# A change to a kernel

A Trainium2 kernel in raw Bass. Each change is traced through the code before it is run; then its result is given, and at the end why.

## The inputs

From the reference program:

~~~python
D_MODEL = 1024
BATCH = 1
SEQ = 256
DEPTH = 1
N_META = 16
EPS = 1e-6
BLOCK = 128
D_RNN = D_MODEL
RG_BLOCKS = 8
RG_BS = D_RNN // RG_BLOCKS
CONV_W = 4
RG_C = 8.0
MLA_HEADS = 16
Q_LORA = 384
KV_LORA = 256
QK_NOPE = 64
QK_ROPE = 32
V_DIM = 64
ROPE_BASE = 10000.0
PEER_HEADS = 8
PEER_NKEYS = 128
PEER_EXPERTS = PEER_NKEYS * PEER_NKEYS
PEER_QDIM = 256
PEER_TOPK = 16
IN_SIZES = (D_RNN, D_RNN, Q_LORA, KV_LORA, QK_ROPE, D_MODEL, D_MODEL)
IN_SPLITS = tuple(int(s) for s in np.cumsum(IN_SIZES)[:-1])
D_IN = int(sum(IN_SIZES))
DEPTH_2 = 2
N_A_LAYERS = DEPTH_2 // 2
N_B_LAYERS = DEPTH_2 - N_A_LAYERS
HEAD_DIM = 64
SB_HEADS = D_MODEL // HEAD_DIM
SWA_Q_HEADS = D_MODEL // HEAD_DIM
SWA_KV_HEADS = 4
SWA_GROUP = SWA_Q_HEADS // SWA_KV_HEADS
WINDOW = 128
Q_BLOCK = 128
D_FF = 2816
ROPE_THETA = 10000.0
RMS_EPS = 1e-6
FFN_RES_SCALE = 0.5
_drawn_inputs = setup_inputs
def setup_inputs(seed=0):
    out = dict(first_inputs(seed))
    for name, value in second_inputs(seed + 1).items():
        if name != "x":
            out[name + "_2"] = value
    return out
def setup_inputs(seed=0):
    import zlib
    import numpy as np
    out = dict(_drawn_inputs(seed))
    spreads = {}
    factors = {'norm1_g': 3.878,
     'rg_ba': 8.0,
     'rg_bx': 7.241,
     'q_norm_g': 7.607,
     'kv_norm_g': 7.747,
     'final_g': 4.714,
     'ffn1_norm_2': 4.788,
     'mix_norm_2': 3.901,
     'ffn2_norm_2': 5.967,
     'kv_norm_2': 8.0,
     'swa_sinks_2': 53.056,
     'final_norm_2': 8.289}
    for name, (base, spread) in spreads.items():
        noise = np.random.default_rng([zlib.crc32(name.encode()), seed]).standard_normal(out[name].shape)
        drawn = base * np.exp(spread * noise) if base else spread * noise
        out[name] = __import__('jax').numpy.asarray(drawn.astype(out[name].dtype))
    for name, factor in factors.items():
        out[name] = (out[name] * factor).astype(out[name].dtype)
    return out
~~~

## The kernel

This version passes the check below. Parts that the changes do not touch are left out, as marked.

~~~python
import numpy as np
import concourse.bass as bass
from concourse import mybir
from contextlib import ExitStack
F32 = mybir.dt.float32
F32R = mybir.dt.float32r
U32 = mybir.dt.uint32
ALU = mybir.AluOpType
ACT = mybir.ActivationFunctionType
AX = mybir.AxisListType
P = 128
D = 1024
C = D // P
# ... lines 14 to 23 left out
PH, NKEY, TOPK = 8, 128, 16
TAB = 1281
RAW = 4
# ... lines 27 to 31 left out
def ring_order():
    stages = [("xr", 4, TILE, 4), ("gates", 1, TILE, 8), ("lat", 3, TILE, 3), ("gr", 4, TILE, 4),
              ("uq", 4, 12 * P, 8), ("uk", 1, TILE, 4), ("uv", 1, TILE, 3),
              ("mix", 16, TILE, 16), ("out1", 4, TILE, 0), ("pq", PH, TILE, 0)]
    def ffn(f):
        return [(f"ffi{f}", NF, TILE, NF), (f"ffo{f}", 2 * C, FH * P, 0)]
    stages += ffn(0) + [("qk", 8, TILE, 8), ("sbv", 4, TILE, 2), ("sbo", 4, TILE, 0)]
# ... lines 39 to 42 left out
    for name, blocks, cols, pairs in stages:
# ... lines 44 to 49 left out
        n += 0 if pairs or name == "pq" else C
    return first, width, pair, res, count, order, part, pairs_of
FIRST, WIDTH, PAIR, RES, BLOCKS, ORDER, PART, PAIRS_OF = ring_order()
END = FIRST[ORDER[-1]] + BLOCKS[ORDER[-1]]
# ... lines 54 to 61 left out
AFTER = ("n2", "f0", "mix0", "f1", "kv", "f2", "mix1", "f3")
VECS = [("n1", C), ("cq", 3), ("ckv", 2), ("cw0", C), ("cw1", C), ("cw2", C), ("cw3", C), ("cb", C), ("ba", C),
        ("bx", C), ("lam", C), ("n2", C), ("final1", C), ("f0", C), ("f1", C), ("f2", C), ("f3", C), ("mix0", C),
        ("mix1", C), ("kv", C), ("final2", C)]
NV = sum(n for _, n in VECS)
class Chain:
    def __init__(self, eng, sem):
        self.eng, self.sem, self.n, self.off = eng, sem, 0, 0
    def link(self, ins):
        self.n += 1
        ins.then_inc(self.sem, 1)
        self.eng.wait_ge(self.sem, self.n + self.off)
    def loop(self, count, per, body):
        start = self.n
        with self.eng.Fori(0, count) as i:
            self.off = i * per
            body(i)
# ... lines 79 to 85 stand in the diff
            return ctx.enter_context(nc.sbuf_tensor(name, [P, cols], dt))
        def sem(name):
            return ctx.enter_context(nc.semaphore(name))
        raw = [sb(f"raw{s}", TILE) for s in range(RAW)]
        w_hi = [sb(f"w_hi{s}", TILE, F32R) for s in range(2)]
        w_lo = [sb(f"w_lo{s}", TILE, F32R) for s in range(2)]
        xn_hi, xn_lo = sb("xn_hi", C * T, F32R), sb("xn_lo", C * T, F32R)
        op_hi, op_lo = sb("op_hi", 24 * S, F32R), sb("op_lo", 24 * S, F32R)
        h_all = sb("h_all", C * T)
        arena = sb("arena", 11520)
        half = sb("half", C * S)
        tmp = sb("tmp", 1088)
        acc = [sb(f"acc{i}", T) for i in range(2)]
        tables = sb("tables", TAB + 4 * P)
        keys = sb("keys", 2 * NKEY)
        small = sb("small", TOPK + H)
        picks = sb("picks", 4 * 2 * TOPK)
# ... lines 103 to 146 left out
        q_at = [pulled[3][:, 0:512], q_s[1]] + [q_s[n % 2] for n in range(2, PH)]
# ... lines 148 to 189 left out
        h_new = sem("h_new")
# ... lines 191 to 213 left out
        gathered = [sem(f"gathered{s}") for s in range(4)]
        dot_done, diag_done, row_used = sem("dot_done"), sem("diag_done"), sem("row_used")
        y_tok_act, y_tok_dve, y_back = sem("y_tok_act"), sem("y_tok_dve"), sem("y_back")
        peer_h, h_scaled = sem("peer_h"), sem("h_scaled")
# ... lines 218 to 229 left out
        def each(eng, n, body, tail=0, per=RAW, peel=False):
            first = min(RAW, n - tail) if peel else 0
            for k in range(first):
                body(k, 0)
            turns = (n - tail - first) // per
            if turns >= 2:
                with eng.Fori(0, turns) as i:
                    for u in range(first, first + per):
                        body(u, i * (per // RAW) if per > RAW else i)
            else:
                turns = 0
            for k in range(first + per * turns, n):
                body(k, 0)
        block = ctx.enter_context(nc.Block())
        @block.sync
        def _(sp):
            sp.dma_start(h_t[:, :, :], w["x_t"]).then_inc(x_in, 16)
            sp.dma_start(tables[:, TAB:], w["squares"]).then_inc(first_in, 16)
            sp.dma_start(vecs[:, :], w["vecs"]).then_inc(first_in, 16)
            def load(name):
# ... lines 250 to 262 stand in the diff
                    sp.dma_start(keys[:, :], w["keys"]).then_inc(const_in, 16)
                    sp.dma_start(small[:, :], w["small"]).then_inc(const_in, 16)
# ... lines 265 to 271 stand in the diff
        def _(pool):
            chain = Chain(pool, pool_step)
            pool.memset(eps[:, :], EPS).then_inc(pads, 1)
            pool.memset(xrp[:, :, 0:3], 0.0).then_inc(pads, 1)
            pool.wait_ge(pads, 2)
            for part in ckvn:
                pool.memset(part[:, :, T:TP].bitcast(F32), 0.0).then_inc(pads, 1)
            pool.wait_ge(first_in, 32)
            tap = arena[:, 8800:8800 + T]
            for k in range(2):
                c, y = 2 * k + 1, xc[:, 2 * k + 1, :]
                pool.wait_ge(dve_read, PAIR["xr"] + k + 1)
                chain.link(nc.gpsimd.tensor_scalar(y, xrp[:, c, 0:T], vec("cw0", c), vec("cb", c), ALU.mult, ALU.add))
                for t in (1, 2, 3):
                    chain.link(nc.gpsimd.tensor_scalar(tap, xrp[:, c, t:t + T], vec(f"cw{t}", c), None, ALU.mult))
                    ins = nc.gpsimd.tensor_tensor(y, y, tap, ALU.add)
                    ins.then_inc(conv_pool, 1) if t == 3 else chain.link(ins)
# ... lines 289 to 302 left out
            for n in range(2 * PH):
                pool.wait_ge(expert_in, n + 1)
                for s in range(TOPK):
                    q = TOPK * n + s
                    if q >= 4:
                        pool.wait_ge(row_used, q - 3)
                    at = TOPK * (n % 2) + s
                    pool.indirect_dma_start(pulled[s % 4], None, w["uv_rows"],
                                            bass.IndirectOffsetOnAxis(expert[n // 2 % 2][:, at:at + 1], 0))\
                        .then_inc(gathered[s % 4], 16)
        @block.tensor
        def _(pe):
# ... lines 315 to 329 left out
            def pair_stage(name, x, n=T, norm=None, after=None):
                def body(k, i):
# ... lines 332 to 347 left out
                each(pe, BLOCKS[name], body, per=2 * RAW, peel=norm is not None)
# ... lines 349 to 363 left out
            def residual_stage(name, x, ready):
                def body(k, i):
                    b = FIRST[name] + k
                    split_ready(name, k, i)
                    for c in range(2):
                        n = RES[name] + 2 * k + c
                        if n >= 2:
                            pe.wait_ge(h_new, n - 1 + 8 * i)
# ... lines 372 to 377 left out
                each(pe, BLOCKS[name], body, per=2 * RAW)
# ... lines 379 to 485 left out
            each(pe, BLOCKS["mix"], mix, per=2 * RAW)
            residual_stage("out1", mixed, lambda kk: (mix_lo, kk + 1))
# ... lines 488 to 494 left out
            def query_part(h, n):
                c, kk = n // C, n % C
                if n == 0:
                    split_ready("pq", h, 0)
                    if h >= 2:
                        pe.wait_ge(q_read, h - 1)
                last = mm3(bank[h % 2][:, S * c:S * c + S], tiles(FIRST["pq"] + h, n),
# ... lines 502 to 514 left out
            def add_rows(n, s, i):
                q = 16 * n + s
                pe.wait_ge(diag_done, q + 1 + (0 if isinstance(i, int) else 4 * i))
# ... lines 518 to 532 left out
            for n in range(2 * PH):
                h = n // 2 + 2
                if n % 2 == 0 and h < PH:
                    for s in range(TOPK):
                        query_part(h, s)
                        add_rows(n, s, 0)
                elif n == 1:
                    for s in range(TOPK):
                        if s == 12:
                            key_scores(h)
                        add_rows(n, s, 0)
                else:
                    with pe.Fori(0, 3) as i:
                        for s in range(4):
                            add_rows(n, s, i)
                    if h < PH:
                        key_scores(h)
                    for s in range(12, TOPK):
                        add_rows(n, s, 0)
            for t in range(2):
                pe.wait_ge(y_tok_act, t + 1)
                pe.wait_ge(y_tok_dve, t + 1)
                for c in range(C):
                    last = nc.tensor.transpose(bank[c // 2][:, S * (c % 2) + P * t:S * (c % 2) + P * t + P],
                                               y_tok[:, t, P * c:P * c + P], ident)
# ... lines 558 to 565 stand in the diff
                    name = f"ffo{f}"
                    c, part = k // 2, k % 2
                    n = RES[name] + c
                    split_ready(name, k, i)
                    if part == 0:
                        pe.wait_ge(h_new, n - 1 + 2 * i)
                    for t in range(FH):
                        kk = FH * part + t
                        if k < 2:
                            pe.wait_ge(in_lo, NF * f + kk + 1)
                        last = mm3(bank[4 + n % 2][:, 0:S], tiles(FIRST[name] + k, t),
                                   (inner[0][:, kk, :], inner[1][:, kk, :]), kk == 0, kk == NF - 1)
                    last.then_inc(res_done if part else part_done, 1)
                each(pe, BLOCKS[f"ffo{f}"], down, per=2 * RAW)
            def values_stage(name, blocks, width, per):
                parts = width // 512 or 1
                cols = min(width, 512)
                for k in range(blocks):
                    split_ready(name, k, 0)
                    b = FIRST[name] + k
                    for t in range(2):
                        for hf in range(parts):
                            r, c = (PAIR[name] + t, hf) if parts == 2 else (PAIR[name], t)
                            if k == 0:
                                (odd_free if c else even_free)(r)
                            for kk in range(per):
                                ci = per * k + kk
                                at = width * kk + 512 * hf
                                last = mm3(bank[2 * (r % 2) + c][:, 0:cols],
                                           (xq[0][:, ci, P * t:P * t + P], xq[1][:, ci, P * t:P * t + P]),
                                           (w_hi[b % 2][:, at:at + cols], w_lo[b % 2][:, at:at + cols]),
                                           ci == 0, ci == C - 1)
                            if k == blocks - 1:
                                last.then_inc(odd_done if c else even_done, 1)
# ... lines 600 to 607 stand in the diff
            pe.wait_ge(dve_read, PAIR["sbv"] + 2)
            pe.wait_ge(qk_scaled, 8)
            pe.wait_ge(tables2_in, 16)
            def logits(h):
                base, c = 64 * (h % 2), h // 2
                if h >= 4:
                    pe.wait_ge(z_mask, h - 3)
                rows_ = slice(base, base + 64)
                nc.tensor.matmul(four[h % 4][:, 0:S], qk[rows_, C + c, 0:P], qk[rows_, c, :], start=True, stop=True)
                nc.tensor.matmul(four[h % 4][:, S:S + P], qk[rows_, C + c, P:S], qk[rows_, c, P:S],
                                 start=True, stop=True).then_inc(z_done, 1)
            def suffixes(h):
                pe.wait_ge(sp_done, h + 1)
                if h >= 2:
                    pe.wait_ge(arg_done, h - 1)
                s_, o = sp_t[h % 2], bank[6 + h % 2]
                nc.tensor.matmul(o[:, 0:S], tri, s_[:, 0:S], start=True, stop=False)
# ... lines 625 to 630 left out
                base, o = 64 * (h % 2), bank[h // 2 % 2]
                cols = slice(64 * h, 64 * h + 64)
                nc.tensor.matmul(o[base:base + 64, 0:S], sv[:, 0, cols], wt[h % 2][:, 0:S], start=True, stop=False)
                nc.tensor.matmul(o[base:base + 64, P:S], sv[:, 1, cols], wt[h % 2][:, S:S + P], start=False, stop=True)\
                  .then_inc(sbo_done, 1)
            for h in range(4):
                logits(h)
            for m in range(H // 2):
                suffixes(2 * m)
                suffixes(2 * m + 1)
                for h in (2 * m + 4, 2 * m + 5):
                    if h < H:
                        logits(h)
                if m:
                    sb_values(2 * m - 2)
                    sb_values(2 * m - 1)
# ... lines 647 to 654 stand in the diff
            swiglu(2, "f2")
            def swap_halves_of(k):
                pe.wait_ge(act_read, PAIR["sq"] + k + 1)
                pe.wait_ge(dve_read, PAIR["sq"] + k + 1)
                if k >= 2:
                    pe.wait_ge(q_rot, k - 1)
                for c in range(2):
                    last = nc.tensor.matmul(bank[4 + k % 2][:, S * c:S * c + S], swap, q_sw[:, 2 * k + c, :],
                                            start=True, stop=True)
                last.then_inc(q_swap, 1)
            pair_stage("sq", xq, n=S, norm="mix1", after=lambda k: swap_halves_of(k - 1) if k else None)
            swap_halves_of(3)
            pe.wait_ge(q_rot, 4)
            pe.wait_ge(k_rot, 1)
            def sw_scores(h):
                base, g = 64 * (h % 2), HEAD_AT[h] // 4
# ... lines 671 to 706 left out
        def _(act):
            chain = Chain(act, act_step)
            def round_block(b, cols, i=0):
                act.wait_ge(landed[b % RAW], 16 * (b // RAW + 1) + 16 * i)
                nc.scalar.activation(w_hi[b % 2][:, 0:cols], raw[b % RAW][:, 0:cols], ACT.Copy).then_inc(hi_done, 1)
            def done_of(name, k, i=0):
                if name.startswith("ffo"):
                    n = RES[name] + k // 2
                    return (res_done, n + 1 + 2 * i) if k % 2 else (part_done, PART[name] + k // 2 + 1 + 2 * i)
                if name == "sbv" and k < 3:
                    return part_done, PART[name] + k + 1
                if name == "pq":
                    return q_done, k + 1
                if PAIRS_OF[name] == 0:
                    return res_done, RES[name] + 2 * (k + 1) + 8 * i
                per = max(1, PAIRS_OF[name] // BLOCKS[name])
                if name == "sbv":
                    return odd_done, PAIR[name] + 2
# ... lines 725 to 731 stand in the diff
                    act.wait_ge(*done_of(name, k - 1, i))
                elif b >= 2:
                    prev = ORDER[ORDER.index(name) - 1]
                    act.wait_ge(*done_of(prev, BLOCKS[prev] - 1))
                round_block(b, WIDTH[nxt], i)
            def stage_start(name):
                prev = ORDER[ORDER.index(name) - 1]
                act.wait_ge(*done_of(prev, BLOCKS[prev] - 1))
            def pair_stage(name, body, start=True, tail=0, before=None, after=None, norm=None):
                if start:
                    stage_start(name)
                def step(k, i):
                    round_next(name, k, i)
                    if before:
                        before(k)
                    if norm and k == 0:
# ... lines 748 to 750 left out
                    body(k, i, bank[2 * (r % 2)])
                    if after:
                        after(k)
                each(act, BLOCKS[name], step, tail, peel=norm is not None or name == "ffi2")
            def residual_stage(name, norm=None):
# ... lines 756 to 765 left out
                each(act, BLOCKS[name], step, 1, peel=norm is not None)
# ... lines 767 to 778 left out
            def part(t, at, n, i=0, step=0):
                return t[:, at:at + n] if isinstance(i, int) else t[:, bass.ds(at + step * i, n)]
# ... lines 781 to 919 left out
                turn(1, i)
            copy_pt(H - 1, 0)
            take_o(H // 2 - 1, 0)
            def mix(k, i, ps):
                r = PAIR["mix"] + k
                act.wait_ge(dve_read, r - 1 + 4 * i)
                nc.scalar.activation(sg[k % 2], ps[:, 0:S], ACT.Sigmoid).then_inc(act_read, 1)
            def mix_round(m, i):
                act.wait_ge(mix_f, m + 1 + 2 * i)
                copy(part(op_hi, 2 * C * S + S * m, S, i, 2 * S), xf[1][:, 0:S]).then_inc(mix_hi, 1)
            def step(k, i):
                round_next("mix", k, i)
                if k >= 2 and k % 2 == 0:
                    mix_round(k // 2 - 1, i)
                act.wait_ge(even_done, PAIR["mix"] + k + 1 + 4 * i)
                mix(k, i, bank[2 * ((PAIR["mix"] + k) % 2)])
# ... lines 936 to 943 stand in the diff
                nc.scalar.activation(gw[h % 2][:, 16 * t:16 * t + 16], top["best"], ACT.Exp, bias=top["neg"],
                                     accum_out=top["sum"]).then_inc(top_exp, 1)
            def coefficient(n, s, i):
                q = TOPK * n + s
                i4 = 0 if isinstance(i, int) else 4 * i
                act.wait_ge(dot_done, q + 1 + i4)
                chain.link(nc.scalar.activation(coef[:, s % 4:s % 4 + 1], dots[:, s % 4:s % 4 + 1], ACT.Gelu_apprx_tanh))
                at = TOPK * (n % 2) + s
                g = gw[n // 2 % 2]
                weight = g[:, at:at + 1] if isinstance(i, int) else g[:, bass.ds(at + i4, 1)]
                chain.link(nc.scalar.activation(coef[:, 4 + s % 4:5 + s % 4], coef[:, s % 4:s % 4 + 1], ACT.Copy, scale=weight))
                if q >= 2:
                    act.wait_ge(row_used, q - 1 + i4)
                nc.scalar.activation(diag[s % 2], ident, ACT.Copy, scale=coef[:, 4 + s % 4:5 + s % 4]).then_inc(diag_done, 1)
            round_next("pq", 0)
            norm_root("n2")
            act.wait_ge(h_new, RES["out1"] + C)
# ... lines 961 to 967 left out
            round_next("pq", 1)
            expert_weights(0)
            for n in range(2 * PH):
# ... lines 971 to 974 left out
                        coefficient(n, s, 0)
                if n > 0:
                    chain.loop(2, 8, lambda i: [coefficient(n, s, i) for s in range(4)])
                if 1 <= n < 2 * PH - 2:
                    expert_weights(n + 2)
                for s in range(8, 16):
                    if n == 0 and s == 13:
                        expert_weights(2)
                    if n == 0:
                        coefficient(n, s, 0)
                if n > 0:
                    chain.loop(2, 8, lambda i: [coefficient(n, 8 + s, i) for s in range(4)])
                if n % 2 and n // 2 + 2 < PH:
                    round_next("pq", n // 2 + 2)
            for t in range(2):
                act.wait_ge(row_used, 16 * (2 * PH - 1 + t))
# ... lines 991 to 998 stand in the diff
                    copy(part(op_hi, S * k, S, i, 4 * S), xf[k % 2][:, 0:S]).then_inc(in_hi, 1)
                def up(k, i, ps):
                    if k:
                        hi(k - 1, i)
                    act.wait_ge(gate_in, NF * f + k + 1 + 4 * i)
                    nc.scalar.activation(sg[k % 2], xf[k % 2][:, 0:S], ACT.Silu).then_inc(act_read, 1)
                if norm == "f2":
                    norm_hi(norm, S, xq)
                pair_stage(f"ffi{f}", up, norm=norm if norm != "f2" else None)
                hi(NF - 1, 0)
                residual_stage(f"ffo{f}", following)
            for c in range(C):
                act.wait_ge(xf_done, SPLIT0["f0"] + c + 1)
# ... lines 1012 to 1019 stand in the diff
            stage_start("sbv")
            for k in range(4):
                round_next("sbv", k)
            def over_rms(norm, o, ps, t):
                act.wait_ge(rs_done, NORM[norm] + 1)
                return nc.scalar.activation(o, ps, ACT.Copy, scale=acc[NORM[norm] % 2][:, S + t:S + t + 1])
            for t in range(2):
                r = PAIR["sbv"] + t
                act.wait_ge(even_done, r + 1)
                over_rms("mix0", sv[:, t, 0:512], bank[2 * (r % 2)][:, :], t).then_inc(act_read, 1)
            def exp_in(h, i):
                act.wait_ge(z_mask, h + 1 + 4 * i)
                nc.scalar.activation(az[h % 2], az[h % 2], ACT.Exp).then_inc(soft_exp, 1)
            def log_part(h, i):
                act.wait_ge(soft_exp, h + 1 + 4 * i)
                nc.scalar.activation(az[h % 2], az[h % 2], ACT.Ln, bias=1.0).then_inc(soft_in, 1)
# ... lines 1036 to 1048 left out
                    weights(2 * m - 1, i)
                if m >= 2:
                    sb_take(m - 2, i)
                if not last:
                    exp_in(2 * m + 2, i)
                    exp_in(2 * m + 3, i)
            exp_in(0, 0)
            exp_in(1, 0)
            sb_pair(0, 0)
            sb_pair(1, 0)
            with act.Fori(0, 2) as i:
                sb_pair(2, i)
                sb_pair(3, i)
            sb_pair(6, 0)
            sb_pair(7, 0, last=True)
            weights(H - 2, 0)
            weights(H - 1, 0)
# ... lines 1066 to 1073 stand in the diff
            swiglu(2, "f2", "mix1")
            pair_stage("sq", lambda k, i, ps: copy(q_sw[:, 2 * k, :], ps[:, 0:S]).then_inc(act_read, 1), norm="mix1")
            act.wait_ge(k_rot, 2)
            def sink(h, i):
                act.wait_ge(w_sc, h + 1 + 4 * i)
                src = sinks[:, h:h + 1] if isinstance(i, int) else soft[:, bass.ds(25 + h + 4 * i, 1)]
                copy(four[h % 4][:, P:P + 1], src).then_inc(sink_in, 1)
            def sw_exps(h, i):
                u = h % 4
                act.wait_ge(w_mask, h + 1 + 4 * i)
                if h >= 4:
                    act.wait_ge(w_tr, h - 3 + 4 * i)
                for t, (at, n, dst) in enumerate(((0, P + 1, 0), (P, S + 1, P + 1))):
                    nc.scalar.activation(sw_p[u][:, dst:dst + n], four[u][:, at:at + n], ACT.Exp,
                                         bias=soft[:, 2 * u + t:2 * u + t + 1],
                                         accum_out=soft[:, 8 + 2 * u + t:9 + 2 * u + t]).then_inc(w_exp, 1)
            def sw_copy(h, i):
# ... lines 1091 to 1114 left out
                    sink(h + 2, 0)
                sw_copy(h - 1, 0)
            sw_copy(H - 1, 0)
            sw_take(H // 2 - 1, 0)
            residual_stage("swo", "f3")
            swiglu(3, "f3", None)
            norm_root("final2", S, D)
        @block.vector
        def _(dve):
            v = nc.vector
            chain = Chain(dve, dve_step)
            link = chain.link
            def part(t, at, n, i=0, step=0):
                return t[:, at:at + n] if isinstance(i, int) else t[:, bass.ds(at + step * i, n)]
            def rest_of_block(b, cols, i=0):
                dve.wait_ge(hi_done, b + 1 + 4 * i)
                v.tensor_tensor(w_lo[b % 2][:, 0:cols], raw[b % RAW][:, 0:cols], w_hi[b % 2][:, 0:cols].bitcast(F32),
# ... lines 1132 to 1138 stand in the diff
            def pair_stage(name, body, tail=0, before=None, after=None, norm=None):
                def step(k, i):
                    rest_next(name, k, i)
                    if norm and k == 0:
                        inverse_rms(norm)
                    if before:
                        before(k)
                    r = PAIR[name] + k
                    dve.wait_ge(odd_done, r + 1 + 4 * i)
                    body(k, i, bank[2 * (r % 2) + 1])
                    if after:
                        after(k)
                each(dve, BLOCKS[name], step, tail, peel=norm is not None)
            def square_sum(name, src, n, c, count):
                j = NORM[name]
                a = acc[j % 2][:, 0:n]
# ... lines 1155 to 1193 left out
            def residual_stage(name, norm, scale=1.0):
# ... lines 1195 to 1199 left out
                def chunk(m, i):
                    n = RES[name] + m
                    dve.wait_ge(res_done, n + 1 + 2 * i)
                    hc = h_t[:, m, META:T] if isinstance(i, int) else h_all[:, bass.ds(T * m + META + 2 * T * i, S)]
                    v.scalar_tensor_tensor(hc, bank[4 + n % 2][:, 0:S], scale, hc, ALU.mult, ALU.add).then_inc(h_new, 1)
                    dve.wait_ge(h_new, n + 1 + 2 * i)
                    if after:
                        gain = vec(norm, m) if isinstance(i, int) else vecs[:, bass.ds(V_AT[norm][0] + m + 2 * i, 1)]
# ... lines 1208 to 1210 left out
                    if m == C - 1 and isinstance(i, int):
# ... lines 1212 to 1230 left out
                for k in range(3 * RAW if halves else 0, BLOCKS[name]):
# ... lines 1232 to 1407 left out
                    return
                v.tensor_tensor(acc[0][:, 0:S], sg[1], ps[:, 0:S], ALU.mult).then_inc(dve_read, 1)
                dve.wait_ge(dve_read, r + 1 + 4 * i)
                v.tensor_tensor(xf[1][:, 0:S], xf[0][:, 0:S], acc[0][:, 0:S], ALU.add).then_inc(mix_f, 1)
            def mix_rest(m, i):
                dve.wait_ge(mix_hi, m + 1 + 2 * i)
                at = 2 * C * S + S * m
                v.tensor_tensor(part(op_lo, at, S, i, 2 * S), xf[1][:, 0:S], part(op_hi, at, S, i, 2 * S).bitcast(F32),
                                ALU.subtract).then_inc(mix_lo, 1)
                dve.wait_ge(mix_lo, m + 1 + 2 * i)
            def step(k, i):
                rest_next("mix", k, i)
                if k >= 2 and k % 2 == 0:
                    mix_rest(k // 2 - 1, i)
                dve.wait_ge(odd_done, PAIR["mix"] + k + 1 + 4 * i)
                mix(k, i, bank[2 * ((PAIR["mix"] + k) % 2) + 1])
# ... lines 1424 to 1431 stand in the diff
                if h >= 2:
                    dve.wait_ge(key_done, h - 1)
                both = lambda x: x.rearrange("p (c t) -> p c t", t=S)
                v.tensor_tensor(both(q_at[h]), both(bank[h % 2]), rms_n2[:, 0:S].unsqueeze(1).to_broadcast([P, 2, S]),
                                ALU.mult).then_inc(q_read, 1)
            def top16(values, n, best, index, left):
                link(v.max(best[:, 0:8], values))
                yield
                link(v.max_index(index[:, 0:8], best[:, 0:8], values))
                yield
                link(v.match_replace(left, best[:, 0:8], values, -3.0e38))
                yield
                link(v.max(best[:, 8:16], left))
                yield
                link(v.max_index(index[:, 8:16], best[:, 8:16], left))
                yield
            iota = small[:, 0:TOPK]
            def pick(dst, which, values):
                hit = top["hit"].rearrange("p (k a) -> p k a", a=TOPK)
                link(v.tensor_tensor(hit, which.unsqueeze(2).to_broadcast([P, TOPK, TOPK]),
                                     iota.unsqueeze(1).to_broadcast([P, TOPK, TOPK]), ALU.is_equal))
                yield
                link(v.tensor_tensor(hit, hit, values.unsqueeze(1).to_broadcast([P, TOPK, TOPK]), ALU.mult))
# ... lines 1455 to 1457 left out
            def experts(n):
# ... lines 1459 to 1465 left out
                cand = top["cand"].rearrange("p (a b) -> p a b", b=TOPK)
                link(v.tensor_tensor(cand, top["t1"].unsqueeze(2).to_broadcast([P, TOPK, TOPK]),
                                     top["t2"].unsqueeze(1).to_broadcast([P, TOPK, TOPK]), ALU.add))
# ... lines 1469 to 1480 left out
                if n >= 4:
                    dve.wait_ge(row_used, TOPK * (n - 3))
# ... lines 1483 to 1491 left out
            def dot(n, s, i):
                q = 16 * n + s
                i4 = 0 if isinstance(i, int) else 4 * i
                turns = q // 4 + 1
                dve.wait_ge(gathered[s % 4], 16 * turns + (0 if isinstance(i, int) else 16 * i))
# ... lines 1497 to 1503 left out
            rest_next("pq", 0)
# ... lines 1505 to 1513 left out
            rest_next("pq", 1)
            for n in range(2 * PH):
                if n < 2 * PH - 2:
                    steps = experts(1 if n == 0 else n + 2)
                    for s in range(TOPK):
# ... lines 1519 to 1521 left out
                        if n % 2 and n // 2 + 2 < PH and s == 8:
# ... lines 1523 to 1528 left out
                if n % 2 and n // 2 + 2 < PH:
                    rest_next("pq", n // 2 + 2)
            for t in range(2):
                dve.wait_ge(row_used, 16 * (2 * PH - 1 + t))
# ... lines 1533 to 1538 left out
            def norm_in_place(name):
# ... lines 1540 to 1543 left out
                dve.wait_ge(rs_done, j + 1)
                for c in range(C):
                    v.scalar_tensor_tensor(hs[:, c, :], hs[:, c, :], vec(name, c), a, ALU.mult, ALU.mult).then_inc(h_scaled, 1)
            inverse_rms("final1")
            rms = acc[NORM["final1"] % 2][:, 0:S]
            s0 = SPLIT0["f0"]
            def f0_rest(c):
                dve.wait_ge(xhi_done, s0 + c + 1)
                v.tensor_tensor(xq[1][:, c, :], xf[c % 2][:, 0:S], xq[0][:, c, :].bitcast(F32), ALU.subtract)\
                 .then_inc(xlo_done, 1)
                dve.wait_ge(xlo_done, s0 + c + 1)
            for c in range(C):
                v.scalar_tensor_tensor(hs[:, c, :], hs[:, c, :], vec("final1", c), rms, ALU.mult, ALU.mult)\
                 .then_inc(h_scaled, 1)
                if c >= 2:
                    f0_rest(c - 2)
                dve.wait_ge(h_scaled, c + 1)
# ... lines 1561 to 1568 stand in the diff
                    norm_apply(norm, hs, S, xq)
                    between()
                def up(k, i, ps):
                    r, n = PAIR[f"ffi{f}"] + k, NF * f + k
                    dve.wait_ge(even_done, r + 1 + 4 * i)
                    v.tensor_tensor(xf[k % 2][:, 0:S], bank[2 * (r % 2)][:, 0:S], rms, ALU.mult).then_inc(gate_in, 1)
                    dve.wait_ge(odd_done, r + 1 + 4 * i)
                    v.tensor_tensor(u, ps[:, 0:S], rms, ALU.mult).then_inc(up_in, 1)
                    dve.wait_ge(up_in, n + 1 + 4 * i)
                    dve.wait_ge(act_read, r + 1 + 4 * i)
                    v.tensor_tensor(xf[k % 2][:, 0:S], sg[k % 2], u, ALU.mult).then_inc(dve_read, 1)
                def lo(k, i):
                    n = NF * f + k
                    dve.wait_ge(in_hi, n + 1 + 4 * i)
                    v.tensor_tensor(part(op_lo, S * k, S, i, 4 * S), xf[k % 2][:, 0:S],
                                    part(op_hi, S * k, S, i, 4 * S).bitcast(F32), ALU.subtract).then_inc(in_lo, 1)
                    dve.wait_ge(in_lo, n + 1 + 4 * i)
                def step(k, i):
                    rest_next(f"ffi{f}", k, i)
                    if k:
                        lo(k - 1, i)
                    if k == 0 and norm != "f2":
                        inverse_rms(norm)
                    up(k, i, bank[2 * ((PAIR[f"ffi{f}"] + k) % 2) + 1])
                each(dve, NF, step, peel=True)
# ... lines 1594 to 1601 stand in the diff
                 .then_inc(dve_read, 1)
                dve.wait_ge(act_read, PAIR["qk"] + k + 1 + 4 * i)
                q = part(arena, 2 * S * k, S, i, 8 * S)
                v.tensor_tensor(q, q, inverse[:, 0:S], ALU.mult).then_inc(qk_scaled, 1)
            pair_stage("qk", qk_in, norm="mix0")
            for k in range(4):
                rest_next("sbv", k)
            for t in range(2):
                r = PAIR["sbv"] + t
                dve.wait_ge(odd_done, r + 1)
                v.tensor_scalar(sv[:, t, 512:D], bank[2 * (r % 2) + 1][:, :], inverse[:, S + t:S + t + 1], None, ALU.mult)\
                 .then_inc(dve_read, 1)
            dve.wait_ge(tables2_in, 16)
            def masked_logits(h, i):
                u = h % 4
                dve.wait_ge(z_done, h + 1 + 4 * i)
                if h >= 4:
# ... lines 1619 to 1640 left out
                softplus(2 * m, i)
                softplus(2 * m + 1, i)
                if not last:
                    masked_logits(2 * m + 2, i)
                    masked_logits(2 * m + 3, i)
                exponents(2 * m, i)
                exponents(2 * m + 1, i)
                if m >= 2:
                    sb_rest(m - 2, i)
            masked_logits(0, 0)
            masked_logits(1, 0)
            sb_pair(0, 0)
            sb_pair(1, 0)
            chain.loop(2, 4, lambda i: (sb_pair(2, i), sb_pair(3, i)))
            sb_pair(6, 0)
            sb_pair(7, 0, last=True)
# ... lines 1657 to 1664 stand in the diff
            pair_stage("kvv", lambda k, i, ps: v.tensor_scalar(v_sh[:, 1, :], ps[:, 0:S], inverse_kv[:, S + 1:S + 2], None,
                                                               ALU.mult).then_inc(dve_read, 1))
            def rotate_keys():
                dve.wait_ge(act_read, PAIR["kvk"] + 1)
                dve.wait_ge(dve_read, PAIR["kvk"] + 1)
                over = inverse_kv[:, 0:S].unsqueeze(1).to_broadcast([P, 2, S])
                link(v.tensor_tensor(k_raw[:, :, :], k_raw[:, :, :], over, ALU.mult))
                for base in (0, 64):
                    for dst, src in ((base, base + 32), (base + 32, base)):
                        v.tensor_copy(k_sh[dst:dst + 32, :, :], k_raw[src:src + 32, :, :]).then_inc(k_half, 1)
                dve.wait_ge(k_half, 4)
                both = lambda x: x.unsqueeze(1).to_broadcast([P, 2, S])
                link(v.tensor_tensor(k_sh[:, :, :], k_sh[:, :, :], both(sin2), ALU.mult))
                link(v.tensor_tensor(k_raw[:, :, :], k_raw[:, :, :], both(cos2), ALU.mult))
                v.tensor_tensor(k_sh[:, :, :], k_sh[:, :, :], k_raw[:, :, :], ALU.add).then_inc(k_rot, 1)
                v.tensor_scalar(sinks, small[:, TOPK:TOPK + H], 1.0 / SCALE, None, ALU.mult).then_inc(k_rot, 1)
# ... lines 1681 to 1748 left out
def arrange(a):
# ... lines 1750 to 1769 left out
    w["out1"] = tiles_of(a["w_out"][0], 2)
    w["pq"] = tiles_of(a["peer_wq"][0], 2)
# ... lines 1772 to 1782 left out
    w["sbo"] = tiles_of(a["sb_w_o_2"][0], 2)
# ... lines 1784 to 1790 left out
         "ba": a["rg_ba"][0], "bx": a["rg_bx"][0], "lam": a["rg_lambda"][0], "n2": a["norm2_g"][0],
         "final1": a["final_g"], "f0": a["ffn1_norm_2"][0], "f1": a["ffn2_norm_2"][0], "f2": a["ffn1_norm_2"][1],
         "f3": a["ffn2_norm_2"][1], "mix0": a["mix_norm_2"][0], "mix1": a["mix_norm_2"][1], "kv": a["kv_norm_2"],
         "final2": a["final_norm_2"], **{f"cw{t}": a["conv_w"][0][t] for t in range(4)}}
    w["vecs"] = np.concatenate([cols(v[name]) for name, _ in VECS], axis=1)
    p = np.arange(P)[:, None]
    no = f(-1e30)
    mask = np.concatenate([np.where(np.arange(SA)[None] <= p + META, f(0), no),
                           np.where(np.arange(SB)[None] <= p + META + P, f(0), no)], axis=1)
    cos, sin = rope_tables(T, ROPE, 10000.0, 4)
    w["tables1"] = np.concatenate([mask, cos, sin], axis=1).astype(f)
    w["squares"] = np.concatenate([np.ones((P, P)), np.eye(P), p >= p.T, (p ^ 32) == p.T], axis=1).astype(f)
    sinks = a["swa_sinks_2"][0][HEAD_AT]
    w["small"] = np.concatenate([np.tile(np.arange(TOPK, dtype=f), (P, 1)), np.tile(sinks, (P, 1))], axis=1)
    before = np.where(p < p.T, f(0), no)
    sb_mask = np.concatenate([before, np.zeros((P, P), f), before], axis=1)
    j = np.arange(S)[None]
# ... lines 1808 to 1814 stand in the diff
    w = arrange({k: np.asarray(m) for k, m in inputs.items()})
# ... lines 1816 to 1821 stand in the diff
~~~

## The check

Each version is built for the chip and then run in the instruction-level simulator with its race detector on. The run must end, and the outputs must be finite and agree with the reference within bounds. A version can fail by a data race, a semaphore race, a deadlock, NaN or inf, wrong values, a read of memory that it has not written, or a refusal by the build. The simulator fills memory that was never written with NaN and refuses most reads of bytes that still belong to an earlier tile. The race detector takes semaphore waits and drains, with what follows from them, as order. Queue order serves between TensorE's matmuls and transposes, except in the row-tile case below; on another engine it does not order a compute instruction's write after an earlier compute instruction's read, whatever the distance. It also counts as data races, when nothing orders them, two engines on one PSUM bank and 32-partition quadrant, reads included; two matmuls from different row tiles of one tiling mode into one bank and quadrant; and two Pool instructions in which different Q7 cores both read or both write the same 16 partitions, the cores being counted from each operand's start partition. A wait on an engine's compute instruction covers its earlier compute instructions. Most reads of SBUF or PSUM bytes last written under another tensor's name are refused, padding included.

## Change 1, to the kernel above

~~~diff
--- before.py
+++ after.py
@@ -79,7 +79,7 @@
         self.off = 0
         assert self.n - start == per, (self.n - start, per)
         self.n = start + per * count
-def program(nc, w, out, stop):
+def program(nc, w, out):
     ctx = ExitStack()
     with ctx:
         def sb(name, cols, dt=F32):
@@ -250,13 +250,15 @@
                 src, cols = w[name], WIDTH[name]
                 def body(k, i):
                     b = FIRST[name] + k
+                    if name == "ffi0" and k == 1:
+                        sp.wait_ge(gathered[0], 16 * (2 * PH * TOPK // 4))
                     if b >= RAW:
                         sp.wait_ge(lo_done, b - RAW + 1 + 4 * i)
                     at = src[bass.ds(k + 4 * i, 1), :, :] if not isinstance(i, int) else src[k:k + 1, :, :]
                     sp.dma_start(raw[b % RAW][:, 0:cols], at.rearrange("a p n -> (a p) n"))\
                       .then_inc(landed[b % RAW], 16)
-                each(sp, BLOCKS[name], body)
-            for name in ORDER[:ORDER.index(stop) + 1]:
+                each(sp, BLOCKS[name], body, peel=name == "ffi0")
+            for name in ORDER:
                 load(name)
                 if name == "xr":
                     sp.dma_start(tables[:, 0:960], w["tables1"]).then_inc(const_in, 16)
@@ -265,7 +267,7 @@
                 if name == "pq":
                     sp.wait_ge(h_new, RES["out1"] + C)
                     sp.dma_start(tables[:, 0:TAB], w["tables2"]).then_inc(tables2_in, 16)
-            sp.wait_ge(*((h_scaled, C) if stop == "pq" else (h_scaled, 2 * C) if stop == ORDER[-1] else (h_new, RES[stop] + C)))
+            sp.wait_ge(h_scaled, 2 * C)
             sp.dma_start(out, hs).then_inc(stored, 16)
             sp.wait_ge(stored, 16)
         @block.gpsimd
@@ -558,8 +560,6 @@
             last.then_inc(y_back, 1)
             pe.wait_ge(peer_h, C)
             norm_sum("final1", S)
-            if stop == "pq":
-                return
             def swiglu(f, norm):
                 pair_stage(f"ffi{f}", xq, n=S, norm=norm)
                 def down(k, i):
@@ -600,8 +600,6 @@
                     if k < blocks - 1:
                         last.then_inc(part_done, 1)
             swiglu(0, "f0")
-            if stop == "ffo0":
-                return
             pair_stage("qk", xq, n=S, norm="mix0")
             values_stage("sbv", 4, D, 2)
             pe.wait_ge(act_read, PAIR["sbv"] + 2)
@@ -647,8 +645,6 @@
             sb_values(H - 2)
             sb_values(H - 1)
             residual_stage("sbo", o2, lambda kk: (sbo_lo, kk + 1))
-            if stop == "sbo":
-                return
             swiglu(1, "f1")
             pair_stage("kvk", xq, n=S, norm="kv")
             values_stage("kvv", 1, S, C)
@@ -725,7 +721,7 @@
                 return odd_done, PAIR[name] + per * (k + 1) + 4 * per * i
             def round_next(name, k, i=0):
                 b = FIRST[name] + k + 1
-                if b >= END or (name == stop and k == BLOCKS[name] - 1 and isinstance(i, int)):
+                if b >= END:
                     return
                 nxt = name if k + 1 < BLOCKS[name] else ORDER[ORDER.index(name) + 1]
                 if k >= 1 or not isinstance(i, int):
@@ -936,8 +932,6 @@
             each(act, BLOCKS["mix"], step, peel=True)
             mix_round(C - 1, 0)
             residual_stage("out1", "n2")
-            if stop == "out1":
-                return
             def expert_weights(n):
                 h, t = n // 2, n % 2
                 act.wait_ge(top_max, n + 1)
@@ -991,8 +985,6 @@
                 copy(y_tok[:, t, 0:512], bank[4 + 2 * t][:, :]).then_inc(y_tok_act, 1)
             squares("final1", hs, S, peer_h, squares2)
             norm_root("final1", S, D)
-            if stop == "pq":
-                return
             def swiglu(f, norm, following):
                 def hi(k, i):
                     act.wait_ge(dve_read, PAIR[f"ffi{f}"] + k + 1 + 4 * i)
@@ -1012,8 +1004,6 @@
                 copy(xq[0][:, c, :], xf[c % 2][:, 0:S]).then_inc(xhi_done, 1)
                 nc.scalar.activation(squares2[:, c, :], hs[:, c, :], ACT.Square).then_inc(sq_done, 1)
             swiglu(0, "f0", "mix0")
-            if stop == "ffo0":
-                return
             def qk_in(k, i, ps):
                 copy(part(arena, 2 * S * k, S, i, 8 * S), ps[:, 0:S]).then_inc(act_read, 1)
             pair_stage("qk", qk_in, norm="mix0")
@@ -1066,8 +1056,6 @@
             sb_take(H // 2 - 2, 0)
             sb_take(H // 2 - 1, 0)
             residual_stage("sbo", "f1")
-            if stop == "sbo":
-                return
             swiglu(1, "f1", "kv")
             pair_stage("kvk", lambda k, i, ps: copy(k_raw[:, 0, :], ps[:, 0:S]).then_inc(act_read, 1), norm="kv")
             pair_stage("kvv", lambda k, i, ps: over_rms("kv", v_sh[:, 0, :], ps[:, 0:S], 0).then_inc(act_read, 1))
@@ -1132,7 +1120,7 @@
                                 ALU.subtract).then_inc(lo_done, 1)
             def rest_next(name, k, i=0):
                 b = FIRST[name] + k + 1
-                if b >= END or (name == stop and k == BLOCKS[name] - 1 and isinstance(i, int)):
+                if b >= END:
                     return
                 nxt = name if k + 1 < BLOCKS[name] else ORDER[ORDER.index(name) + 1]
                 rest_of_block(b, WIDTH[nxt], i)
@@ -1424,8 +1412,6 @@
             each(dve, BLOCKS["mix"], step, peel=True)
             mix_rest(C - 1, 0)
             residual_stage("out1", "n2")
-            if stop == "out1":
-                return
             rms_n2 = acc[NORM["n2"] % 2]
             def take_queries(h):
                 dve.wait_ge(q_done, h + 1)
@@ -1561,8 +1547,6 @@
                 v.tensor_scalar(xf[c % 2][:, 0:S], hs[:, c, :], vec("f0", c), None, ALU.mult).then_inc(xf_done, 1)
             f0_rest(C - 2)
             f0_rest(C - 1)
-            if stop == "pq":
-                return
             def swiglu(f, norm, following, between=None):
                 rms, u = acc[NORM[norm] % 2][:, 0:S], acc[(NORM[norm] + 1) % 2][:, 0:S]
                 if norm == "f2":
@@ -1594,8 +1578,6 @@
                 lo(NF - 1, 0)
                 residual_stage(f"ffo{f}", following, 0.5)
             swiglu(0, "f0", "mix0")
-            if stop == "ffo0":
-                return
             inverse = acc[NORM["mix0"] % 2]
             def qk_in(k, i, ps):
                 v.tensor_tensor(part(arena, 2 * S * k + S, S, i, 8 * S), ps[:, 0:S], inverse[:, 0:S], ALU.mult)\
@@ -1657,8 +1639,6 @@
             sb_rest(H // 2 - 2, 0)
             sb_rest(H // 2 - 1, 0)
             residual_stage("sbo", "f1")
-            if stop == "sbo":
-                return
             swiglu(1, "f1", "kv")
             inverse_kv = acc[NORM["kv"] % 2]
             pair_stage("kvk", lambda k, i, ps: v.tensor_copy(k_raw[:, 1, :], ps[:, 0:S]).then_inc(dve_read, 1), norm="kv")
@@ -1808,7 +1788,6 @@
     swa_mask = np.concatenate([np.where(p.T <= p, f(0), no), np.zeros((P, 1), f), np.where((j > p) & (j <= p + P), f(0), no)], axis=1)
     w["tables2"] = np.concatenate([sb_mask, swa_mask, *rope_tables(S, 64, 10000.0, 2)], axis=1).astype(f)
     return {k: np.ascontiguousarray(m) for k, m in w.items()}
-STOP = ORDER[-1]
 def kernel(**inputs):
     import concourse.bacc as bacc
     from concourse.bass_utils import run_bass_kernel_spmd
@@ -1816,6 +1795,6 @@
     nc = bacc.Bacc("TRN2", target_bir_lowering=False, num_devices=1)
     aps = {k: nc.dram_tensor(f"in_{k}", m.shape, mybir.dt.from_np(m.dtype), kind="ExternalInput").ap() for k, m in w.items()}
     out = nc.dram_tensor("out_t", (P, C, S), F32, kind="ExternalOutput").ap()
-    program(nc, aps, out, STOP)
+    program(nc, aps, out)
     r = run_bass_kernel_spmd(nc, [{f"in_{k}": m for k, m in w.items()}], core_ids=[0])
     return r.results[0]["out_t"].transpose(2, 1, 0).reshape(1, S, D)
~~~

### Trace

1. Hunks in order.
- `program(nc, w, out)`: the `stop` parameter goes.
- SP `load`: at `name == "ffi0" and k == 1` a wait on `gathered[0]`; `each` gets `peel=name == "ffi0"`; the stage loop runs over all of `ORDER`. Touches `raw`, `landed`, `lo_done`, `gathered[0]`.
- SP tail: the conditional wait becomes `sp.wait_ge(h_scaled, 2 * C)`.
- PE: three early returns go ("pq", "ffo0", "sbo").
- ACT: `round_next` tests only `b >= END`; four returns go ("out1", "pq", "ffo0", "sbo").
- DVE: `rest_next` likewise; four returns go.
- Host: `STOP` and the argument go.

2. The removed returns. The old call passed `STOP = ORDER[-1]`. The stages list puts "pq" before "ffi0", then "qk", "sbv", "sbo", and the kernel goes on to "swo" and `swiglu(3, ...)`, so none of "out1", "pq", "ffo0", "sbo" is `ORDER[-1]`. Every `if stop == ...: return` was false in the passing version. The removed blocks hold only `return`, so no wait or increment leaves with them.

3. The SP tail. The old expression gave `(h_scaled, C)` for "pq", `(h_scaled, 2 * C)` for the last stage, otherwise an `h_new` count. With `stop == ORDER[-1]` the middle arm was taken: 16. The new text is 16 as well. The loop `ORDER[:ORDER.index(stop) + 1]` was all of `ORDER`. Identical.

4. `round_next` and `rest_next`. The dropped arm was true for the last stage with `k == BLOCKS - 1` and an integer `i`. There `b = FIRST[last] + BLOCKS[last]`, and `END = FIRST[ORDER[-1]] + BLOCKS[ORDER[-1]]`, so `b >= END` already returns. The arm was redundant, and no call reaches `ORDER[index + 1]` past the list.

5. Is a use of `stop` left behind as an undefined name? The printed lines use `stop=` only as a matmul keyword. Lines left out cannot be inspected, but they are marked as untouched; nothing printed points to such a use.

6. The wait's value. `16 * (2 * PH * TOPK // 4)` with `PH` 8 and `TOPK` 16 is 16 * 64 = 1024. Pool runs `for n in range(2 * PH)` and `for s in range(TOPK)`, 256 gathers, each with `.then_inc(gathered[s % 4], 16)`. Slot 0 takes s = 0, 4, 8, 12 in each n, 64 gathers, total 1024. The final total equals the wait, so it can be met, and only once every slot-0 gather has landed. The last is q = 252.

7. Can the value be met by a mixture of increments? The Trainium skill's DMA page warns that two DMAs in flight on one semaphore make intermediate counts ambiguous. Gather q waits `row_used, q - 3`, so for q = 252 it needs 249 rows used, which covers row 248, whose `dot` waited for its own gather. Slot 0 therefore has one DMA in flight at a time. Moreover 1024 is the full total, so no partial mixture reaches it. DVE already waits for the same value on that semaphore: the `dot` of row 252 waits for 16 * 64 = 1024. No clear of `gathered` is printed.

8. Does the new wait close a cycle? SP blocks at ffi0 block 1 until gather 252 lands. What must SP have issued before that for the gathers to proceed? Gather q needs `expert_in` up to 16 and `row_used`; these need the queries of heads 0 to 7, hence weight blocks "pq" 0 to 7. SP issues all of "pq" before "ffi0", since `ORDER` runs in sequence. After "pq" SP waits `h_new, RES["out1"] + C` and loads `tables2`, as before. Those steps precede the new wait.

9. Which ffi0 blocks does the PEER phase itself need? ACT calls `round_next("pq", n // 2 + 2)` for odd n with `n // 2 + 2 < PH`: n = 1 gives 2, n = 11 gives 7, n = 13 gives 8 and is excluded. `round_next("pq", 7)` has `b = FIRST["pq"] + 8`, block ffi0 0. ACT then waits `landed` for that block, in the PEER loop at n = 11, while rows of n = 12 to 15 are still to come. This is the dangerous case: had the wait stood at k == 0, ACT would stall before the last coefficients and the gathers with it. The guard is `k == 1`, so block 0 is issued before the wait. Its own wait is `lo_done, b - RAW + 1`, the low part of pq block 4, which DVE writes through `rest_next` in the same loop at an earlier n. DVE's `rest_next("pq", 7)` needs only `hi_done` for block 0.

10. Block ffi0 1 is first asked for by `round_next("ffi0", 0)`, inside `pair_stage("ffi0", ...)`, which ACT reaches after the y-token copies and `norm_root("final1", ...)`; those wait `row_used` 16 * 15 and 16 * 16. At that point every gather has been consumed. On DVE `rest_next("ffi0", 0)` likewise follows `f0_rest`. So nothing upstream of gather 252 waits for block 1, 2 or 3. SP issues no other DMA that the PEER phase needs: `keys`, `small` and `tables1` go under "xr". The cycle is not there.

11. The peel in `each` for SP. `ffo` blocks hold `FH` tiles, two parts, and `kk == NF - 1` closes the sum, so NF = 2 * FH, 22 for 2816 / 128. Before: five turns over k = 0..3, then 20 and 21. Now `first = min(4, 22) = 4`; `body(0..3, 0)` static; `turns = (22 - 4) // 4 = 4`; the loop takes u = 4..7 with `i` since `per` equals `RAW`; then k from 20, so 20 and 21.

12. Addresses in it. At u = 4, i = 0 the source is block 4; at u = 7, i = 3 it is 7 + 12 = 19. Slots `b % RAW` repeat every four blocks, so each u keeps its slot. `lo_done` waits are `b - 3 + 4 * i`: for u = 4, i = 3 that is FIRST + 13, the count for block 16 in its slot, whose previous tenant was block 12. The order of the 22 DMAs and their `landed` totals are unchanged. The static blocks use `src[k:k + 1, :, :]`.

13. The wait with `k == 1` now stands only in the peeled body, executed once. Even in a loop it would have been harmless, since the total does not fall. It adds order on SP and removes none; the `lo_done` wait that protects `raw` follows it in the same body. Every DMA of "ffi0" past block 0 merely starts later, so no new pair of accesses arises.

14. Weighing. The printed changes are dead-code removal, the peel and one satisfiable wait. The riskiest new point is the SP wait against ACT's need of ffi0 block 0 at n = 11, closed by `if name == "ffi0" and k == 1`, which lets block 0 go first. The residue is an unseen use of `stop` in omitted lines. Forecast: the version should pass.

Verdict before the run: it passes the check (chance of passing: 95 in 100).

### Result

The version passed the check.

## Why change 1 passed

A near version deadlocked:

~~~text
DeadlockException: Deadlock detected!
simulate(): machine quiescent with 15 timeline(s) still parked — deadlock:
  Core 0: SP waits for PL, PL waits for PE, PE waits for ACT, ACT waits for SP.
  The program has branches, so an instruction said to be still to come may never run.
  Core 0: SP is stuck at I-196 (RegisterMove, just after kernel.py:269): gathered0 (Sem168) is 784 and must be >= 1024. PL I-1532 (DMACopy, kernel.py:312) would add 16, but comes 1 instruction after I-1531, where PL is stuck; 14 more instructions would add to it.
[cut]
~~~

From that version to this one:

~~~diff
--- before.py
+++ after.py
@@ -251,4 +251,6 @@
                 def body(k, i):
                     b = FIRST[name] + k
+                    if name == "ffi0" and k == 1:
+                        sp.wait_ge(gathered[0], 16 * (2 * PH * TOPK // 4))
                     if b >= RAW:
                         sp.wait_ge(lo_done, b - RAW + 1 + 4 * i)
@@ -256,8 +258,6 @@
                     sp.dma_start(raw[b % RAW][:, 0:cols], at.rearrange("a p n -> (a p) n"))\
                       .then_inc(landed[b % RAW], 16)
-                each(sp, BLOCKS[name], body)
+                each(sp, BLOCKS[name], body, peel=name == "ffi0")
             for name in ORDER:
-                if name == "ffi0":
-                    sp.wait_ge(gathered[0], 16 * 2 * PH * TOPK // 4)
                 load(name)
                 if name == "xr":
~~~

The delicate point is the new SP wait for 1024 on `gathered[0]`, the total of 64 slot-0 gathers at 16 each. ACT needs a block of the stage that holds that wait before the gathers end: at n = 11 `round_next("pq", n // 2 + 2)` is `round_next("pq", 7)`, whose block is `FIRST["pq"] + 8`, ffi0 block 0, and `round_block` waits for its `landed`. The guard `if name == "ffi0" and k == 1:` lets block 0 go first. Block 1 is asked for only by `round_next("ffi0", 0)`, after the gathers have been used.

The near version put the same wait before `load(name)`, so block 0 was held too. Its message gives the cycle: SP waits for Pool, Pool for PE, PE for ACT, ACT for SP. The count 784 is 49 gathers, so q = 192 (n = 12, s = 0) was the last counted on that slot. The next, q = 196, waits `row_used` 193, hence row 192, the first row after ACT's n = 11 trip. The missing 240 is 15 gathers, the one named plus 14. That ACT stood exactly at that `landed` wait is likely; the part of the message shown gives an instruction for SP and Pool, but for ACT only the engine.

The rule, that a wait must not precede what its own increments depend on, follows from the code and the message. The peel makes the wait run once; that it is needed was not run.

On a chip. No chip run of this version is shown, and a pass in the simulator leaves that open.

The trace in hindsight. The forecast was right. Step 9 decided it: it found ACT's need of ffi0 block 0 at n = 11 and said that a wait at k == 0 would stall the gathers, which the near version's run bears out. Step 6's count holds (256 gathers, 64 per slot, 64 * 16 = 1024), as do step 7's row 248 and step 12's `lo_done` count of FIRST + 13. Step 5 rested on left-out lines for a leftover `stop`; the passing run shows no such use that breaks the build. Step 11 read NF as 22 from 2816 / 128 and the printed loops, its definition being left out.

To carry over. When a wait for the final count of a semaphore is put into a prefetching load queue, find which loads behind it the increments' own producers still ask for, the first block of the next stage included, and check that those are issued ahead of the wait.
